# A change to a kernel

A Trainium2 kernel in Tile. Each change is traced through the code before it is run; then its result is given, and at the end why.

## The inputs

From the reference program:

~~~python
D_MODEL = 2048
BATCH = 1
SEQ = 256
DEPTH = 1
HEAD_DIM = 128
NSA_HEADS = 8
NSA_KV_HEADS = 2
CMP_LEN = 32
CMP_STRIDE = 16
CMP_HIDDEN = 2 * HEAD_DIM
SEL_BLOCK = 64
SEL_TOP_N = 16
NSA_WINDOW = 512
NSA_Q_CHUNK = 64
SWA_HEADS = 8
SWA_KV_HEADS = 2
SWA_WINDOW = 128
MOBA_HEADS = 8
MOBA_KV_HEADS = 2
MOBA_BLOCK = 256
MOBA_TOP_K = 3
MOBA_Q_CHUNK = 16
BAND_BLOCK = 128
N_BUCKETS = 32
BUCKET_MAX_DIST = 128
TOTAL_HEADS = NSA_HEADS + SWA_HEADS + MOBA_HEADS
N_BRANCHES = 3
MIX_WIDTH = NSA_HEADS * HEAD_DIM
D_FF = 4 * D_MODEL
RMS_EPS = 1e-6
NEG_INF = -1e30
FORCE_SCORE = 1e30
TINY = 1e-30
SPLIT_POINTS = tuple(int(v) for v in np.cumsum(SPLIT_SIZES)[:-1])
D_IN = sum(SPLIT_SIZES)
MEM_LEN = 256
EPS = 1e-6
POOL_WINDOWS = (2, 4, 8, 16)
POOL_GROUP_DIM = D_MODEL // 8
POOL_DIM = POOL_GROUP_DIM * len(POOL_WINDOWS)
HGRN_DK = 128
HGRN_DV = 128
HGRN_HEADS = D_MODEL // 256
HGRN_DIM = HGRN_HEADS * HGRN_DK
MIX_DIM = POOL_DIM + HGRN_DIM
IN_DIM = POOL_DIM + 4 * HGRN_DIM
def setup_inputs(seed=0):
    out = dict(first_inputs(seed))
    for name, value in second_inputs(seed + 1).items():
        if name != "x":
            out[name + "_2"] = value
    return out
def setup_inputs(seed=0):
    import zlib
    import numpy as np
    out = dict(_drawn_inputs(seed))
    spreads = {}
    factors = {'cmp_pos': 2.849,
     'swa_sinks': 8.0,
     'norm_mix': 7.232,
     'pool_scale_2': 3.863,
     'hgrn_norm_2': 8.0,
     'norm_xattn_2': 6.613,
     'norm_mem_2': 4.675,
     'norm_final_2': 7.973,
     'norm_mlp': 3.277,
     'norm_ffn_2': 8.0}
    for name, (base, spread) in spreads.items():
        noise = np.random.default_rng([zlib.crc32(name.encode()), seed]).standard_normal(out[name].shape)
        drawn = base * np.exp(spread * noise) if base else spread * noise
        out[name] = jnp.asarray(drawn.astype(out[name].dtype))
    for name, factor in factors.items():
        out[name] = (out[name] * factor).astype(out[name].dtype)
    return out
~~~

## The kernel

This version passes the check below. Parts that the changes do not touch are left out, as marked.

~~~python
import math
from contextlib import ExitStack
import numpy as np
import concourse.bass as bass
import concourse.tile as tile
from concourse import mybir
F32 = mybir.dt.float32
F32R = mybir.dt.float32r
I32 = mybir.dt.int32
U8 = mybir.dt.uint8
AF = mybir.ActivationFunctionType
ALU = mybir.AluOpType
AX = mybir.AxisListType
PSUM = bass.MemoryType.PSUM
DRAM = bass.MemoryType.DRAM
D = 2048
S = 256
P = 128
HD = 128
KK = 2
CB = 512
EPS = 1e-6
TINY = 1e-30
NEG = -1e30
N_LEVELS = 8
def _blocks(w, cols=None):
    w = np.asarray(w)
    k, n = w.shape
    w = w.reshape(k // (P * KK), KK, P, n // CB, CB)
    return np.ascontiguousarray(w.transpose(3, 0, 2, 1, 4))
def _col(v):
    v = np.asarray(v).reshape(-1)
    return np.ascontiguousarray(v.reshape(-1, P).T)
def _nat(x):
    return np.ascontiguousarray(np.asarray(x).reshape(2, P, -1).transpose(1, 0, 2))
def _trans(x):
    x = np.asarray(x).reshape(S, -1).T
    return np.ascontiguousarray(x.reshape(-1, P, S).transpose(1, 0, 2))
def _bucket(dist):
    n = np.maximum(dist, 0)
    ratio = np.log(np.maximum(n, 1).astype(np.float32) / np.float32(16)) / np.float32(math.log(8.0))
    large = np.minimum(16 + (ratio * np.float32(16)).astype(np.int32), 31)
    return np.where(n < 16, n, large)
# ... lines 44 to 73 left out
        same = (s[:, None] // (2 * w)) == (s[None, :] // (2 * w))
# ... lines 75 to 124 left out
        a["xw" + n] = _blocks(g["xattn_w" + n + "_2"][0])
    r = np.concatenate([g["router_group_2"][0], g["router_expert_2"][0]], axis=1)
    a["router"] = np.ascontiguousarray(r.reshape(16, P, 20).transpose(1, 0, 2))
    a["w_gate"] = np.stack([_blocks(g["w_gate_2"][0, e])[0] for e in range(16)])
    a["w_up"] = np.stack([_blocks(g["w_up_2"][0, e])[0] for e in range(16)])
    a["w_down"] = np.stack([_blocks(g["w_down_2"][0, e]) for e in range(16)])
    a.update(_constants())
    return a
class Operand:
    def __init__(self, alloc, kt, name, n=S):
        self.per = 1024 // n
        self.hi = [alloc([self.per, n], F32R, name + "h") for _ in range(kt // self.per)]
        self.lo = [alloc([self.per, n], F32R, name + "l") for _ in range(kt // self.per)]
    def at(self, k, ts):
        g, j = divmod(k, self.per)
        return self.hi[g][:, j, ts], self.lo[g][:, j, ts]
    def group(self, k0, n, ts):
        g, j = divmod(k0, self.per)
        return self.hi[g][:, j:j + n, ts], self.lo[g][:, j:j + n, ts]
def tile_model(ctx, tc, A, out, dbg=None, upto=99):
    nc = tc.nc
    sb = ctx.enter_context(tc.tile_pool(name="sb", bufs=1))
    ps = ctx.enter_context(tc.tile_pool(name="ps", bufs=1, space=PSUM))
    dr = ctx.enter_context(tc.tile_pool(name="dr", bufs=1, space=DRAM))
    V, SC, G, T = nc.vector, nc.scalar, nc.gpsimd, nc.tensor
    N_RAW, N_HI, N_LO, N_S4, N_S2 = 6, 4, 4, 29, 10
    N_GATHER = 4
    def s4(shape, dt=F32, name="s4"):
        return sb.tile([P] + shape, dt, tag="S4", bufs=N_S4, name=name)
    def s2(shape, dt=F32, name="s2"):
        assert int(np.prod(shape)) <= 512
        return sb.tile([P] + shape, dt, tag="S2", bufs=N_S2, name=name)
    def s1(shape, dt=F32, name="s1"):
        assert int(np.prod(shape)) <= 256
        return sb.tile([P] + shape, dt, tag="S1", bufs=4, name=name)
    def tiny(shape, dt=F32, name="tn", bufs=16):
        assert int(np.prod(shape)) <= 8
        return sb.tile([P] + shape, dt, tag="tiny", bufs=bufs, name=name)
    def keep(shape, name, dt=F32, p=P):
        return sb.tile([p] + shape, dt, tag="k_" + name, name=name)
    def const(name, eng=None, dt=F32):
        a = A[name]
        t = sb.tile(list(a.shape), dt, tag="k_" + name, name=name)
        (eng or nc.gpsimd).dma_start(t, a)
        return t
    def acc(name="acc"):
        return ps.tile([P, CB], F32, tag="acc", bufs=4, name=name)
    def misc(name="ms", dt=F32):
        return ps.tile([P, CB], dt, tag="ms", bufs=4, name=name)
    def bc(ap, n):
        return ap.unsqueeze(len(ap.shape)).to_broadcast(list(ap.shape) + [n])
    def row_all(name, off, n):
        a = A[name]
        return bass.AP(tensor=a.tensor, offset=a.offset + off, ap=[[0, P], [1, n]])
    def dump(name, ap):
        if dbg is not None and name in dbg:
            nc.sync.dma_start(dbg[name], ap)
    def wtile(src, shape, eng=None):
        raw = sb.tile([P] + shape, F32, tag="raw", bufs=N_RAW, name="raw")
        (eng or nc.sync).dma_start(raw, src)
        hi = sb.tile([P] + shape, F32R, tag="whi", bufs=N_HI, name="whi")
        SC.copy(hi, raw)
        lo = sb.tile([P] + shape, F32R, tag="wlo", bufs=N_LO, name="wlo")
        V.tensor_sub(lo, raw, hi.bitcast(F32))
        return hi, lo
    def mm3(o, x, wh, wl, first, last):
        xh, xl = x
        T.matmul(o, xh, wh, start=first, stop=False)
        T.matmul(o, xh, wl, start=False, stop=False)
        T.matmul(o, xl, wh, start=False, stop=last)
    TS = [slice(0, P), slice(P, 2 * P)]
    def dense_block(x, kt, src):
        p = [acc(), acc()]
        for kq in range(kt // KK):
            wh, wl = wtile(src[kq], [KK, CB])
            for k in range(KK):
                kk = kq * KK + k
                for t in range(2):
                    mm3(p[t], x.at(kk, TS[t]), wh[:, k], wl[:, k], kk == 0, kk == kt - 1)
        return p
    def split(dst, src, scale=None):
        h, l = dst
        if scale is None:
            SC.copy(h, src)
            V.tensor_sub(l, src, h.bitcast(F32))
        else:
            SC.mul(h, src, scale)
            V.scalar_tensor_tensor(l, src, scale, h.bitcast(F32), op0=ALU.mult, op1=ALU.subtract)
    def transposed(nat, n=4, mk=None):
        p = (mk or misc)("tp")
        for j in range(n):
            T.transpose(p[:, j * P:(j + 1) * P], nat[:, j * P:(j + 1) * P], ident)
        return p[:, :n * P].rearrange("p (j t) -> p j t", j=n)
    def operand(kt, name):
        return Operand(s4, kt, name)
    def norm_operand(dst, k0, t, nat, gain):
        p = transposed(nat)
        y = s2([4, P], name="gx")
        V.tensor_mul(y, p, bc(gain[:, k0:k0 + 4], P))
        split(dst.group(k0, 4, TS[t]), y)
    def sumsq(ss, t, j, src):
        sq = s2([CB], name="sq")
        SC.activation(sq, src, AF.Square, accum_out=ss[:, t, j:j + 1])
    def rstd_of(ss, n, name, m=2):
        v = keep([m], "rsv" + name)
        V.tensor_reduce(v, ss, op=ALU.add, axis=AX.X)
        return rstd_from(v, n, name, m)
    def rstd_from(v, n, name, m=2):
        r = keep([m], "rsr" + name)
        q = keep([m], "rsq" + name)
        V.tensor_scalar(v, v, 1.0 / n, EPS, op0=ALU.mult, op1=ALU.add)
        G.tensor_tensor(r, v, mhalf[:, 0:1].to_broadcast([P, m]), op=ALU.pow)
        V.tensor_mul(q, r, r)
        V.tensor_mul(q, q, v)
        V.tensor_scalar(q, q, -0.5, 1.5, op0=ALU.mult, op1=ALU.add)
        V.tensor_mul(r, r, q)
        return r
    def times(r, c, name):
        y = keep([r.shape[1]], name)
        V.tensor_scalar(y, r, c, None, op0=ALU.mult)
        return y
# ... lines 246 to 250 left out
    for c in range(4):
        cs = slice(4 * c, 4 * c + 4)
        xt = s4([4, S], name="xt")
        nc.sync.dma_start(xt, A["x_tr"][:, cs])
        V.tensor_mul(xt, xt, bc(gain1[:, cs], S))
        split(h1.group(4 * c, 4, slice(0, S)), xt)
    def gated(tiles, after):
        for tl in tiles:
            flat = tl.rearrange("p a b -> p (a b)") if len(tl.shape) == 3 else tl
            V.tensor_copy(flat[:, 0:1], after)
    def load_nat(name, eng, after=None):
        ts = []
        for nb in range(4):
            x = s4([2, CB], name="xn")
            if after is not None:
                gated([x], after)
            eng.dma_start(x, A[name][:, :, nb * CB:(nb + 1) * CB])
            ts.append(x)
        return ts
    def stats(tiles, name):
        ss = keep([2, 4], "ss" + name)
        for nb in range(4):
            for t in range(2):
                sumsq(ss, t, nb, tiles[nb][:, t])
        return rstd_of(ss, D, name)
    r1 = stats(load_nat("x_nat", nc.gpsimd), "n1")
    rq = times(r1, HD ** -0.5, "rq")
    rh = times(r1, 0.5, "rh")
    relb = const("rel_bias")
    oneh, mrow, brow = [s2([CB], name="b%d" % j) for j in range(3)]
    nc.gpsimd.dma_start(oneh[:32], A["c_onehot"])
    nc.gpsimd.dma_start(mrow[:24], A["c_maskrow"])
    pb = misc("pb")
    T.matmul(pb[:24, :], relb, oneh[:32], start=True, stop=True)
    V.tensor_add(brow[:24], pb[:24, :], mrow[:24])
    bdr = dr.tile([24, CB], F32, name="bdr")
    nc.gpsimd.dma_start(bdr, brow[:24])
    def bias_tile(h0, nh=4, j0=0, n=S, after=None):
        b = s4([nh, n], name="bias")
        if after is not None:
            gated([b], after)
        src = bass.AP(tensor=bdr.tensor, offset=bdr.offset + h0 * CB + 384 - j0 - n, ap=[[1, P], [CB, nh], [1, n]])
        nc.gpsimd.dma_start(b, src)
        return b
    def backward(b, h0, nh, c, n, step=1):
        base = b[:, h0, c:c + 1]
        return bass.AP(tensor=base.tensor, offset=base.offset,
                       ap=[list(base.ap[0]), [b.shape[2], nh], [-step, n]])
    def evac_nat(p, scale, mk=None):
        y = s2([CB], name="nat")
        SC.mul(y, p, scale)
        return y
    def block_T(p, dst, j0, scale):
        for t in range(2):
            tp = transposed(evac_nat(p[t], scale[:, t:t + 1]))
            V.tensor_copy(dst[:, j0:j0 + 4, TS[t]], tp)
    def evac_block(p, scale, name):
        y = s4([2, CB], name=name)
        for t in range(2):
            SC.mul(y[:, t], p[t], scale[:, t:t + 1])
        return y
    W = A["w_in"]
    akT = s4([4, S], name="akT")
    block_T(dense_block(h1, 16, W[0]), akT, 0, r1)
    def q_blocks(w, name):
        qs = []
        for j in range(2):
            q = s4([4, S], name=name)
            block_T(dense_block(h1, 16, w[j]), q, 0, rq)
            qs.append(q)
        return qs
    aqT = q_blocks(W[1:3], "aqT")
    acT = s4([4, S], name="acT")
    block_T(dense_block(h1, 16, W[3]), acT, 0, r1)
    av = evac_block(dense_block(h1, 16, W[4]), r1, "av")
    wag = s2([16, 24], name="wag")
    nc.gpsimd.dma_start(wag, A["w_agate"])
    wagh = s2([16, 24], F32R, name="wagh")
    wagl = s2([16, 24], F32R, name="wagl")
    split((wagh, wagl), wag)
    agate = keep([2, 24], "agate")
    for t in range(2):
        p = misc("pag")
        for k in range(16):
            mm3(p[:, :24], h1.at(k, TS[t]), wagh[:, k], wagl[:, k], k == 0, k == 15)
        SC.activation(agate[:, t], p[:, :24], AF.Tanh, scale=rh[:, t:t + 1])
    V.tensor_scalar(agate, agate, 0.5, 0.5, op0=ALU.mult, op1=ALU.add)
    posT = const("pos_tr")
    w2 = s2([2, 2, P], name="cmp_w2")
    nc.gpsimd.dma_start(w2, A["cmp_w2"])
    hm = const("c_headmask")
    cmask = const("c_cmpmask")
    kcm = keep([2, 15], "kcm")
    Vz = s4([8, P], name="Vz")
    for ty in range(2):
# ... lines 346 to 351 left out
        for half in range(2):
# ... lines 353 to 356 left out
            V.tensor_sub(s[:, :, 32:62], kp[:, ls], s[:, :, 0:30].bitcast(F32))
            st.append(s)
        pc = acc("pc")
        for lq in range(8):
# ... lines 361 to 373 left out
        V.scalar_tensor_tensor(z1[:30], z2[:30], 1.0, z0[:30], op0=ALU.add, op1=ALU.mult)
        pt = misc("pt")
        for k in range(2):
            T.transpose(pt[:, k * 32:k * 32 + 30], z1[:30, k * P:(k + 1) * P], ident[:30, :30])
        zT = s2([2, 30], name="zT")
        V.tensor_copy(zT, pt[:, 0:64].rearrange("p (k c) -> p k c", k=2)[:, :, :30])
        po = misc("po")
        if ty == 0:
            for k in range(2):
                T.matmul(po[:, :30], w2[:, 0, k], zT[:, k], start=k == 0, stop=k == 1)
            V.tensor_scalar(kcm.rearrange("p a b -> p (a b)"), po[:, :30], 0.5, None, op0=ALU.mult)
        else:
            ze = s2([2, 8, 16], name="ze")
            V.memset(ze, 0.0)
            for k in range(2):
                for kv in range(2):
                    src = zT[:, k, kv * 15:(kv + 1) * 15].unsqueeze(1).to_broadcast([P, 4, 15])
                    V.tensor_copy(ze[:, k, kv * 4:(kv + 1) * 4, 0:15], src)
            for k in range(2):
                T.matmul(po[:, :P], ze[:, k].rearrange("p a b -> p (a b)"), w2[:, 1, k], start=k == 0, stop=k == 1)
            V.tensor_mul(Vz, po[:, :P].unsqueeze(1).to_broadcast([P, 8, P]), bc(hm, P))
    def probs(qT, h0, kT, bias, t, gate=None, sink=None):
        nh = 4 if t == 0 else 2
        nk = P * (t + 1)
        Ps = []
        for b in range(4 // nh):
            hl = b * nh
            hh = h0 + hl
            sp = misc("sp")
            sv = sp.rearrange("p (h k) -> p h k", h=nh)
            for j in range(nh):
                T.matmul(sv[:, j], qT[:, hl + j, TS[t]], kT[:, :nk], start=True, stop=True)
            L = s2([nh, nk], name="L")
            V.tensor_add(L, sv, backward(bias, hl, nh, nk - 1, nk))
            nm = tiny([nh], name="nm")
            V.tensor_reduce(nm, L, op=ALU.max, axis=AX.X, negate=True)
            if sink is not None:
                V.tensor_tensor(nm, nm, sink[0][:, hh:hh + nh], op=ALU.min)
            sm = tiny([nh], name="sm")
            for j in range(nh):
                SC.activation(L[:, j], L[:, j], AF.Exp, bias=nm[:, j:j + 1], accum_out=sm[:, j:j + 1])
            if sink is not None:
                e = tiny([nh], name="es")
                V.tensor_add(e, sink[1][:, hh:hh + nh], nm)
                SC.activation(e, e, AF.Exp)
                V.tensor_add(sm, sm, e)
            V.tensor_scalar(sm, sm, TINY, None, op0=ALU.max)
            V.reciprocal(sm, sm)
            if gate is not None:
                V.tensor_mul(sm, sm, gate[:, hh:hh + nh])
            V.tensor_mul(L, L, bc(sm, nk))
            Ps.append(L)
        pt = s4([t + 1, CB], name="PT")
        for kb in range(t + 1):
            tp = misc("tp")
            for j in range(4):
                T.transpose(tp[:, j * P:(j + 1) * P], Ps[j // nh][:, j % nh, kb * P:(kb + 1) * P], ident)
            SC.copy(pt[:, kb], tp)
        return pt
    def pv(o, pt, v, t, first, last):
        for kb in range(t + 1):
            T.matmul(o, v[:, kb], pt[:, kb], start=first and kb == 0, stop=last and kb == t)
    def as4(p):
        return p.rearrange("p (j t) -> p j t", j=4)
    biases = [bias_tile(0), bias_tile(4)]
    bias_far = bias_tile(0, 8, S, P)
    bra = operand(8, "bra")
    ptc = s2([2, P], name="ptc")
    for t in range(2):
        sp = misc("spc")
        sv = sp[:, :P].rearrange("p (h c) -> p h c", h=8)
        for h in range(8):
            T.matmul(sv[:, h, :15], aqT[h // 4][:, h % 4, TS[t]], kcm[:, h // 4], start=True, stop=True)
        L = s2([8, 16], name="Lc")
        V.memset(L, 0.0)
        Lv = L[:, :, :15]
        c0, near = (96, 7) if t == 0 else (224, 15)
        for kv in range(2):
# ... lines 452 to 456 left out
        V.tensor_reduce(nm, Lv, op=ALU.max, axis=AX.X)
# ... lines 458 to 461 left out
        V.tensor_reduce(sm, Lv, op=ALU.add, axis=AX.X)
        V.tensor_scalar(sm, sm, TINY, None, op0=ALU.max)
        V.reciprocal(sm, sm)
        V.tensor_mul(sm, sm, agate[:, t, 0:24:3])
        V.tensor_mul(Lv, Lv, bc(sm, 15))
        tp = misc("tpc")
        T.transpose(tp[:, :P], L.rearrange("p a b -> p (a b)"), ident)
        V.tensor_copy(ptc[:, t], tp[:, :P])
    for kv in range(2):
        h0 = 4 * kv
        for t in range(2):
            psel = probs(aqT[kv], h0, akT[:, kv], biases[kv], t, gate=agate[:, t, 1:24:3])
            pwin = probs(aqT[kv], h0, akT[:, 2 + kv], biases[kv], t, gate=agate[:, t, 2:24:3])
            o = misc("o")
            pv(o, psel, av[:, :, kv * P:(kv + 1) * P], t, True, False)
            pv(o, pwin, av[:, :, 256 + kv * P:256 + (kv + 1) * P], t, False, False)
            for j in range(4):
                T.matmul(o[:, j * P:(j + 1) * P], Vz[:, h0 + j], ptc[:, t], start=False, stop=j == 3)
            split(bra.group(h0, 4, TS[t]), as4(o))
    if dbg and "bra" in dbg:
        dump_op(nc, dbg["bra"], bra)
    if upto <= 1:
        return
    snk = keep([8], "snk")
    nc.gpsimd.dma_start(snk, row_all("sinks", 0, 8))
    nsnk = keep([8], "nsnk")
    V.tensor_scalar(nsnk, snk, -1.0, None, op0=ALU.mult)
    def plain_branch(w, h_off, name, sink=None):
        p = dense_block(h1, 16, w[0])
        kT = s4([2, S], name=name + "kT")
        v = s4([2, S], name=name + "v")
        for t in range(2):
            y = s2([S], name="nat")
            SC.mul(y, p[t][:, :S], r1[:, t:t + 1])
            SC.mul(v[:, t], p[t][:, S:], r1[:, t:t + 1])
            V.tensor_copy(kT[:, :, TS[t]], transposed(y, 2))
        qT = q_blocks(w[1:3], name + "q")
        op = operand(8, name)
        for kv in range(2):
            bias = bias_tile(h_off + 4 * kv, after=qT[kv][:, 0, 0:1])
            for t in range(2):
                pp = probs(qT[kv], 4 * kv, kT[:, kv], bias, t, sink=sink)
                o = misc("o")
                pv(o, pp, v[:, :, kv * P:(kv + 1) * P], t, True, True)
                split(op.group(4 * kv, 4, TS[t]), as4(o))
        return op
    brb = plain_branch(W[5:8], 8, "brb", sink=(nsnk, snk))
    brc = plain_branch(W[8:11], 16, "brc")
    for n, op in (("brb", brb), ("brc", brc)):
        if dbg and n in dbg:
            dump_op(nc, dbg[n], op)
    if upto <= 2:
        return
    mixed = [s4([2, CB], name="mixed") for _ in range(4)]
    mixT = None
    for m, op in enumerate((bra, brb, brc)):
        if m == 2:
            mixT = operand(16, "mixT")
        for nb in range(4):
            pg = dense_block(h1, 16, W[11 + 4 * m + nb])
            gate = []
            for t in range(2):
                g = s2([CB], name="mg")
                SC.activation(g, pg[t], AF.Tanh, scale=rh[:, t:t + 1])
                gate.append(g)
            py = dense_block(op, 8, A["w_branch"][m, nb])
            for t in range(2):
# ... lines 529 to 533 left out
                if m == 2:
                    split(mixT.group(4 * nb, 4, TS[t]), transposed(mixed[nb][:, t]), 0.5)
    if dbg and "mixT" in dbg:
        dump_op(nc, dbg["mixT"], mixT)
    if upto <= 3:
        return
    gain2 = const("norm_mlp")
    x = load_nat("x_nat", nc.gpsimd, mixed[0][:, 0, 0:1])
    h2 = operand(16, "h2")
    def residual_block(nb, p, ss, h, gain):
        for t in range(2):
            V.tensor_add(x[nb][:, t], x[nb][:, t], p[t])
            finish_block(nb, t, ss, h, gain)
    def finish_block(nb, t, ss, h, gain):
        sumsq(ss, t, nb, x[nb][:, t])
        norm_operand(h, 4 * nb, t, x[nb][:, t], gain)
    def dump_x(name):
        if dbg and name in dbg:
            for nb in range(4):
                nc.sync.dma_start(dbg[name][:, :, nb * CB:(nb + 1) * CB], x[nb])
    ss2 = keep([2, 4], "ss2")
    for nb in range(4):
# ... lines 556 to 560 left out
    def mlp_in(c):
        hid = operand(16, "hid")
        for nb in range(4):
            p = dense_block(h2, 16, A["w_mlp_in"][4 * c + nb])
            for t in range(2):
                y = s2([CB], name="hn")
                SC.activation(y, p[t], AF.Relu, scale=r2[:, t:t + 1])
                V.tensor_mul(y, y, y)
                split(hid.group(4 * nb, 4, TS[t]), transposed(y))
        return hid
    gain3 = const("norm_mix_2")
# ... lines 572 to 574 left out
    for c in range(4):
        if c < 3:
            hids.append(mlp_in(c + 1))
        if c == 3:
            h3 = operand(16, "h3")
        for nb in range(4):
            if c == 3:
                gf = s2([CB], name="gf")
                gated([gf], hids[3].hi[nb].bitcast(F32)[:, 0, 0:1])
                nc.gpsimd.dma_start(gf, row_all("norm_final_row", nb * CB, CB))
            p = dense_block(hids[c], 16, A["w_mlp_out"][c, nb])
            for t in range(2):
                xt = x[nb][:, t]
                V.tensor_add(xt, xt, p[t])
                if c == 3:
                    sumsq(ssa, t, nb, xt)
                    V.tensor_mul(xt, xt, gf)
                    sumsq(ssb, t, nb, xt)
                    norm_operand(h3, 4 * nb, t, xt, gain3)
    ra = rstd_of(ssa, D, "na")
    vb = keep([2], "vb")
    V.tensor_reduce(vb, ssb, op=ALU.add, axis=AX.X)
# ... lines 597 to 603 left out
    W = A["w_in_2"]
# ... lines 605 to 609 left out
    for dst, k0 in ((lev, 0), (lev8, 8)):
        n = dst.shape[1]
        raw = s4([n, P], name="levraw")
        gated([raw], rab[:, 0:1])
        nc.gpsimd.dma_start(raw, A["c_levels"][:, k0:k0 + n])
        SC.copy(dst, raw)
    lmask = keep([N_LEVELS, P], "lmask", U8)
    lmf = s4([N_LEVELS, P], name="lmf")
    gated([lmf], rab[:, 0:1])
    nc.gpsimd.dma_start(lmf, A["c_levelmask"])
    V.tensor_copy(lmask, lmf)
    hgn = keep([P], "hgn")
    nc.gpsimd.dma_start(hgn, row_all("hgrn_norm_2", 0, P))
    mixT2 = operand(16, "mixT2")
    def hgrn_half(hb):
        l0, d, lm = [s2([CB], name="lb%d" % j) for j in range(3)]
        gated([l0, d], rab[:, 0:1])
        nc.gpsimd.dma_start(l0, row_all("hgrn_lb", hb * CB, CB))
        nc.gpsimd.dma_start(d, row_all("hgrn_lb", 1024 + hb * CB, CB))
        V.tensor_sub(d, d, l0)
        V.scalar_tensor_tensor(l0, d, -1.0, d, op0=ALU.mult, op1=ALU.max)
        SC.activation(l0, l0, AF.Exp, scale=-1.0)
        SC.activation(l0, l0, AF.Ln, bias=one)
        V.scalar_tensor_tensor(l0, d, 0.0, l0, op0=ALU.max, op1=ALU.add)
        V.tensor_sub(lm, d, l0)
        def b2(ap):
            return ap.unsqueeze(1).to_broadcast([P, 2, CB])
# ... lines 637 to 642 left out
        V.scalar_tensor_tensor(a, f, 0.0, a, op0=ALU.min, op1=ALU.subtract)
# ... lines 644 to 650 left out
        V.scalar_tensor_tensor(a, a, 0.0, b, op0=ALU.max, op1=ALU.add)
        V.tensor_sub(a, a, b2(l0))
        lf = (s4([2, CB], F32R, name="lfh"), s4([2, CB], F32R, name="lfl"))
        split(lf, a)
        def silu2(p, name):
            y = s4([2, CB], name=name)
            for t in range(2):
                th = s2([CB], name="th")
                SC.activation(th, p[t], AF.Tanh, scale=rab_h[:, t:t + 1])
                SC.mul(y[:, t], p[t], rab[:, t:t + 1])
                V.scalar_tensor_tensor(y[:, t], th, 1.0, y[:, t], op0=ALU.add, op1=ALU.mult)
            return y
# ... lines 663 to 673 left out
        for h in range(4):
# ... lines 675 to 678 left out
            for t in range(2):
                E = s4([8, P], name="E")
                for half in range(2):
                    pl = misc("pl")
                    lv = lev8 if t == 1 and half == 0 else lev[:, 4 * half:4 * half + 4]
                    T.matmul(pl, lf[0][:, t, hd], lv, start=True, stop=False)
# ... lines 685 to 688 left out
                for l in range(1, N_LEVELS):
# ... lines 690 to 692 left out
                    V.tensor_mul(ev[:, :, 1], ev[:, :, 1], qv[:, :, 1])
                E0.append(E)
                for half in range(2):
                    sp = misc("hs")
                    for j in range(4):
                        l = 4 * half + j
                        lhs, rhs = (kt, qt) if l == 0 else (E[:, l], E[:, l])
                        T.matmul(sp[:, j * P:(j + 1) * P], lhs, rhs, start=True, stop=True)
                    for j in range(4):
                        V.copy_predicated(sc[:, t], lmask[:, 4 * half + j], sp[:, j * P:(j + 1) * P])
            sp = misc("ho")
            T.matmul(sp[:, :P], E0[0][:, 0], E0[1][:, 0], start=True, stop=True)
            V.tensor_copy(sc[:, 2], sp[:, :P])
            po = misc("o")
            T.matmul(po[:, 0:P], sc[:, 0], v[:, 0, hd], start=True, stop=True)
            T.matmul(po[:, P:2 * P], sc[:, 1], v[:, 1, hd], start=True, stop=False)
# ... lines 709 to 711 left out
        for t in range(2):
# ... lines 713 to 718 left out
            V.tensor_mul(o2[t], o2[t], bc(r, P))
            split(mixT2.group(8 + 4 * hb, 4, TS[t]), transposed(o2[t].rearrange("p a b -> p (a b)")), 0.5)
    for hb in range(2):
        hgrn_half(hb)
    u = [evac_block(dense_block(h3, 16, W[8 + j]), rab, "u") for j in range(2)]
    pws = keep([8], "pws")
    nc.gpsimd.dma_start(pws, A["pool_scale_2"])
    for g in range(4):
        band = s2([2, S], name="band")
        pw = s2([2, S], name="pw")
        gated([band, pw], u[g // 2][:, 0, 0:1])
        nc.gpsimd.dma_start(band, A["c_band"][:, :, g])
        nc.gpsimd.dma_start(pw, A["pool_w"][:, g])
        pp = misc("pp")
        for c in range(2):
            cc = 2 * (g % 2) + c
# ... lines 735 to 738 left out
        V.tensor_copy(pT.rearrange("p a b -> p (a b)"), pp)
        po = misc("po")
        for dd in range(2):
            for c in range(2):
                T.matmul(po[:, dd * S:(dd + 1) * S], pw[:, c, dd * P:(dd + 1) * P], pT[:, c], start=c == 0, stop=c == 1)
        for dd in range(2):
            k = 2 * g + dd
            h, l = mixT2.at(k, slice(0, S))
            split((h, l), po[:, dd * S:(dd + 1) * S], pws[:, k:k + 1])
    if dbg and "mixT2" in dbg:
        dump_op(nc, dbg["mixT2"], mixT2)
# ... lines 750 to 754 left out
    for nb in range(4):
# ... lines 756 to 766 left out
    for c in range(4):
        mt, mn = s4([4, S], name="mt"), s4([2, CB], name="mn")
        gated([mt, mn], mixT2.lo[3].bitcast(F32)[:, 0, 0:1])
        nc.gpsimd.dma_start(mn, A["mem_nat"][:, :, c * CB:(c + 1) * CB])
        nc.gpsimd.dma_start(mt, A["mem_tr"][:, 4 * c:4 * c + 4])
        V.tensor_mul(mt, mt, bc(gm[:, 4 * c:4 * c + 4], S))
        split(memh.group(4 * c, 4, slice(0, S)), mt)
        for t in range(2):
            sumsq(ssm, t, c, mn[:, t])
# ... lines 776 to 778 left out
    for j in range(4):
# ... lines 780 to 783 left out
        block_T(dense_block(h5, 16, A["xwq"][j]), qT, 0, r5q)
        sp = misc("xs")
        for t in range(2):
            for k in range(4):
# ... lines 788 to 790 left out
        V.tensor_reduce(nm, sv, op=ALU.max, axis=AX.X, negate=True)
        L = s2([2, S], name="xL")
        for t in range(2):
            SC.activation(L[:, t], sv[:, t], AF.Exp, bias=nm[:, t:t + 1], accum_out=sm[:, t:t + 1])
        V.reciprocal(sm, sm)
        V.tensor_mul(L, L, bc(sm, S))
        tp = misc("tp")
        for mb in range(2):
            for t in range(2):
                T.transpose(tp[:, mb * S + t * P:mb * S + (t + 1) * P], L[:, t, mb * P:(mb + 1) * P], ident)
        pT = s2([2, S], name="xPT")
        V.tensor_copy(pT.rearrange("p a b -> p (a b)"), tp)
        for b in range(2):
            po = misc("xo")
            for dd in range(2):
                d0 = (2 * b + dd) * P
                for mb in range(2):
                    T.matmul(po[:, dd * S:(dd + 1) * S], v[:, mb, d0:d0 + P], pT[:, mb], start=mb == 0, stop=mb == 1)
            split(oT.group(4 * j + 2 * b, 2, slice(0, S)), po.rearrange("p (a b) -> p a b", a=2))
    gain6 = const("norm_ffn_col")
    wr = s2([16, 20], name="wr")
    gated([wr], oT.hi[0].bitcast(F32)[:, 0, 0:1])
    nc.gpsimd.dma_start(wr, A["router"])
    ss6 = keep([2, 4], "ss6")
    hn = []
    prt = [misc("prt%d" % t) for t in range(2)]
    for nb in range(4):
        p = dense_block(oT, 16, A["xwo"][nb])
        gr = s2([CB], name="gr")
        gated([gr], oT.hi[nb].bitcast(F32)[:, 0, 0:1])
        nc.gpsimd.dma_start(gr, row_all("norm_ffn_2_row", nb * CB, CB))
        hn.append((s4([2, CB], F32R, name="hnh"), s4([2, CB], F32R, name="hnl")))
        for t in range(2):
            xt = x[nb][:, t]
            V.tensor_add(xt, xt, p[t])
            sumsq(ss6, t, nb, xt)
            y = s2([4, P], name="gx")
            V.tensor_mul(y, transposed(xt), bc(gain6[:, 4 * nb:4 * nb + 4], P))
            yn = s2([CB], name="gn")
            V.tensor_mul(yn, xt, gr)
            split((hn[nb][0][:, t], hn[nb][1][:, t]), yn)
            for j in range(4):
                k = 4 * nb + j
                T.matmul(prt[t][:, :20], y[:, j], wr[:, k], start=k == 0, stop=k == 15)
    r6 = rstd_of(ss6, D, "n6")
    dump_x("x4")
    if upto <= 8:
        return
    def small(shape, name):
        return keep(shape, "rt_" + name)
    down4 = const("c_down4")
    before = const("c_before")
    iota = const("c_iota")
    ones = keep([P], "ones")
    V.memset(ones, 1.0)
    dn = down4.unsqueeze(1).to_broadcast([P, 2, 4])
    def first_max(z, name):
        m = small([2], name + "m")
        V.tensor_reduce(m, z, op=ALU.max, axis=AX.X)
        o = small([2, 4], name + "o")
        V.tensor_tensor(o, z, bc(m, 4), op=ALU.is_equal)
        V.tensor_mul(o, o, dn)
        f = small([2], name + "f")
        V.tensor_reduce(f, o, op=ALU.max, axis=AX.X)
        V.tensor_tensor(o, o, bc(f, 4), op=ALU.is_equal)
        return m, o
    lg = small([2, 20], "lg")
    for t in range(2):
        V.tensor_scalar(lg[:, t], prt[t][:, :20], r6[:, t:t + 1], None, op0=ALU.mult)
    gm4, gs4 = small([2], "gm"), small([2], "gs")
# ... lines 861 to 864 left out
    V.tensor_reduce(gs4, pg, op=ALU.add, axis=AX.X)
    V.reciprocal(gs4, gs4)
    V.tensor_mul(pg, pg, bc(gs4, 4))
    ptop, oh = first_max(pg, "g")
    le = small([2, 4, 4], "le")
    V.tensor_mul(le, lg[:, :, 4:20].rearrange("p t (g e) -> p t g e", g=4), bc(oh, 4))
    sel = small([2, 4], "sel")
    V.tensor_reduce(sel, le.rearrange("p t g e -> p t e g"), op=ALU.add, axis=AX.X)
    v1, oh1 = first_max(sel, "a")
    V.scalar_tensor_tensor(sel, oh1, NEG, sel, op0=ALU.mult, op1=ALU.add)
    v2, oh2 = first_max(sel, "b")
    e2, w1 = small([2], "e2"), small([2], "w1")
    V.tensor_sub(e2, v2, v1)
    SC.activation(e2, e2, AF.Exp)
    V.tensor_scalar(w1, e2, 1.0, None, op0=ALU.add)
    V.reciprocal(w1, w1)
    V.tensor_mul(w1, w1, ptop)
    r6h, r62 = times(r6, 0.5, "r6h"), small([2], "r62")
    V.tensor_mul(r62, r6, r6h)
    V.tensor_mul(w1, w1, r62)
    V.tensor_mul(e2, e2, w1)
    comb = small([2, 5], "comb")
    V.tensor_mul(oh1, oh1, bc(w1, 4))
    V.tensor_mul(oh2, oh2, bc(e2, 4))
    V.tensor_add(comb[:, :, 0:4], oh1, oh2)
    V.tensor_copy(comb[:, :, 4], r6h)
    pr = misc("pr")
    T.matmul(pr[:, 0:4], before, oh[:, 0], start=True, stop=True)
    T.matmul(pr[:, 4:8], before, oh[:, 1], start=True, stop=False)
    T.matmul(pr[:, 4:8], ones, oh[:, 0], start=False, stop=True)
    T.matmul(pr[:, 8:12], ones, oh[:, 0], start=True, stop=False)
    T.matmul(pr[:, 8:12], ones, oh[:, 1], start=False, stop=True)
    rk4, rank = small([2, 4], "rk4"), small([2], "rank")
    V.tensor_mul(rk4, pr[:, 0:8].rearrange("p (t g) -> p t g", t=2), oh)
    V.tensor_reduce(rank, rk4, op=ALU.add, axis=AX.X)
    def gather(slot0, members):
        n = len(members)
        N = n * P
        sel = [(s2 if n <= 4 else s4)([n, P], F32R, name="Pm") for _ in range(2)]
        for t in range(2):
            for m, member in enumerate(members):
                V.tensor_scalar(sel[t][:, m], iota[:, slot0:slot0 + P], rank[:, t:t + 1], member[:, t],
                                op0=ALU.is_equal, op1=ALU.mult)
        per = 1024 // N
        hi = [s4([per, N], F32R, name="hgh") for _ in range(16 // per)]
        lo = [s4([per, N], F32R, name="hgl") for _ in range(16 // per)]
        kb = CB // N
        for k0 in range(0, 16, kb):
            for part, op in ((0, hi), (1, lo)):
                pg = acc("pg")
                for j in range(kb):
                    b, c = divmod(k0 + j, 4)
                    for t in range(2):
                        T.matmul(pg[:, j * N:(j + 1) * N], hn[b][part][:, t, c * P:(c + 1) * P],
                                 sel[t].rearrange("p a b -> p (a b)"), start=t == 0, stop=t == 1)
                dst = op[k0 // per][:, k0 % per:k0 % per + kb].rearrange("p a b -> p (a b)")
                if part == 0:
                    SC.copy(dst, pg)
                else:
                    V.tensor_copy(dst, pg)
        got = []
        for m in range(n):
            tp = acc("tp")
            for t in range(2):
                T.transpose(tp[:, TS[t]], sel[t][:, m].bitcast(F32), ident)
            back = s1([2, P], F32R, name="back")
            V.tensor_copy(back.rearrange("p a b -> p (a b)"), tp[:, :S])
            pc = acc("pc")
            for t in range(2):
                T.matmul(pc[:, :5], sel[t][:, m].bitcast(F32), comb[:, t], start=t == 0, stop=t == 1)
            cs = tiny([5], name="cs")
            V.tensor_copy(cs, pc[:, :5])
            ms = slice(m * P, (m + 1) * P)
            got.append((lambda k, ms=ms: (hi[k // per][:, k % per, ms], lo[k // per][:, k % per, ms]), cs, back))
        return got
    def experts(hg, cs, back, weights, last=False):
        ya = [misc("ya") for _ in range(4)]
        for e in range(4):
            wg, wu, wd, eng = weights(e)
            pp = []
            for w in (wg, wu):
                p = acc("gu")
                for kq in range(8):
                    wh, wl = wtile(w[kq], [KK, CB], eng)
                    for k in range(KK):
                        kk = kq * KK + k
                        mm3(p, hg(kk), wh[:, k], wl[:, k], kk == 0, kk == 15)
                pp.append(p)
            sg, hid = s2([CB], name="sg"), s2([CB], name="hid")
            SC.activation(sg, pp[0], AF.Tanh, scale=cs[:, 4:5])
            V.scalar_tensor_tensor(hid, sg, 1.0, pp[0], op0=ALU.add, op1=ALU.mult)
            V.scalar_tensor_tensor(hid, hid, cs[:, e:e + 1], pp[1], op0=ALU.mult, op1=ALU.mult)
            hh, hl = s2([4, P], F32R, name="hh"), s2([4, P], F32R, name="hl")
            split((hh, hl), transposed(hid, 4, acc))
            for nb in range(4):
                for kq in range(2):
                    wh, wl = wtile(wd[nb, kq], [KK, CB], eng)
                    for k in range(KK):
                        kk = kq * KK + k
                        mm3(ya[nb], (hh[:, kk], hl[:, kk]), wh[:, k], wl[:, k],
                            e == 0 and kk == 0, e == 3 and kk == 3)
        for nb in range(4):
            yh, yl = s2([CB], F32R, name="yh"), s2([CB], F32R, name="yl")
            split((yh, yl), ya[nb])
            for t in range(2):
                po = acc("un")
                T.matmul(po, back[:, t], yh, start=True, stop=False)
                T.matmul(po, back[:, t], yl, start=False, stop=True)
                V.tensor_add(x[nb][:, t], x[nb][:, t], po)
    def static(g):
        return lambda e: (A["w_gate"][4 * g + e], A["w_up"][4 * g + e], A["w_down"][4 * g + e], nc.sync)
    for g0 in range(0, 4, N_GATHER):
        got = gather(0, [oh[:, :, g:g + 1] for g in range(g0, g0 + N_GATHER)])
        for g in range(g0, g0 + N_GATHER):
            experts(*got[g - g0], static(g))
    late = got[-1][1][:, 0:1]
    over, osum = small([4], "over"), small([2], "osum")
    V.tensor_scalar(over, pr[:, 8:12], 128.0, None, op0=ALU.is_gt)
    V.tensor_reduce(osum[:, 0:1], over, op=ALU.add, axis=AX.X)
    gi = small([4], "gi")
    V.tensor_scalar(gi, down4, -1.0, 4.0, op0=ALU.mult, op1=ALU.add)
    V.tensor_mul(gi, gi, over)
    V.tensor_reduce(osum[:, 1:2], gi, op=ALU.add, axis=AX.X)
    oint = keep([2], "rt_oint", I32)
    V.tensor_copy(oint, osum)
    mem4, member = small([2, 4], "mem4"), small([2, 1], "member")
    V.tensor_mul(mem4, oh, over.unsqueeze(1).to_broadcast([P, 2, 4]))
    V.tensor_reduce(member[:, :, 0], mem4, op=ALU.add, axis=AX.X)
    any_over = nc.values_load(oint[0:1, 0:1], min_val=0, max_val=1)
    which = nc.values_load(oint[0:1, 1:2], engines=(mybir.EngineType.Activation,), min_val=0, max_val=3)
    with tc.If(any_over > 0):
        def dyn(name, e):
            w = A[name][bass.ds(which * 4 + e, 1)]
            return w.rearrange("a b c p k n -> (a b) c p k n") if len(w.shape) == 6 else w.rearrange(
                "a b p k n -> (a b) p k n")
        got = gather(P, [member])
        experts(*got[0], lambda e: (dyn("w_gate", e), dyn("w_up", e), dyn("w_down", e), nc.scalar))
    dump_x("x5")
    ss7 = keep([2, 4], "ss7")
    for nb in range(4):
        for t in range(2):
            sumsq(ss7, t, nb, x[nb][:, t])
    r7 = rstd_of(ss7, D, "n7")
    for nb in range(4):
        gr = s2([CB], name="gr")
        gated([gr], late)
        nc.gpsimd.dma_start(gr, row_all("norm_final_2_row", nb * CB, CB))
        for t in range(2):
            xt = x[nb][:, t]
            V.scalar_tensor_tensor(xt, xt, r7[:, t:t + 1], gr, op0=ALU.mult, op1=ALU.mult)
            nc.sync.dma_start(out[TS[t], nb * CB:(nb + 1) * CB], xt)
def dump_op(nc, dst, op):
    n = len(op.hi)
    for g in range(n):
        nc.sync.dma_start(dst[0, :, g * op.per:(g + 1) * op.per], op.hi[g].bitcast(F32))
        nc.sync.dma_start(dst[1, :, g * op.per:(g + 1) * op.per], op.lo[g].bitcast(F32))
def _launch(inputs, build):
    import concourse.bacc as _bacc
    import concourse.tile as _tile
    from concourse.bass_utils import run_bass_kernel_spmd as _run
    arrays = {f"in_{k}": v for k, v in _prepare(inputs).items()}
    nc = _bacc.Bacc("TRN2", target_bir_lowering=False, num_devices=1)
    A = {k[3:]: nc.dram_tensor(k, v.shape, mybir.dt.from_np(v.dtype), kind="ExternalInput").ap()
         for k, v in arrays.items()}
    out = nc.dram_tensor("out", (S, D), F32, kind="ExternalOutput").ap()
    with _tile.TileContext(nc) as tc, ExitStack() as ctx:
        tile_model(ctx, tc, A, out)
    r = _run(nc, [arrays], core_ids=[0])
    return r.results[0]["out"].reshape(1, S, D)
def kernel(**inputs):
    return _launch(inputs, tile_model)
~~~

## The check

Each version is built for the chip and then run in the instruction-level simulator with its race detector on. The run must end, and the outputs must be finite and agree with the reference within bounds. A version can fail by a data race, a semaphore race, a deadlock, NaN or inf, wrong values, a read of memory that it has not written, or a refusal by the build. The simulator fills memory that was never written with NaN and refuses most reads of bytes that still belong to an earlier tile. Tile gives a tile its slot at its first write; tiles of one tag take their slots in the order in which the code first writes them, while other ready work may be reordered; a deadlock over slots is found when the kernel is built.

## Change 1, to the kernel above

~~~diff
--- before.py
+++ after.py
@@ -147,13 +147,16 @@
     ps = ctx.enter_context(tc.tile_pool(name="ps", bufs=1, space=PSUM))
     dr = ctx.enter_context(tc.tile_pool(name="dr", bufs=1, space=DRAM))
     V, SC, G, T = nc.vector, nc.scalar, nc.gpsimd, nc.tensor
-    N_RAW, N_HI, N_LO, N_S4, N_S2 = 6, 4, 4, 29, 10
+    N_RAW, N_HI, N_LO, N_S4, N_S2 = 6, 4, 4, 24, 6
+    N_L = 6
     N_GATHER = 4
     def s4(shape, dt=F32, name="s4"):
         return sb.tile([P] + shape, dt, tag="S4", bufs=N_S4, name=name)
     def s2(shape, dt=F32, name="s2"):
         assert int(np.prod(shape)) <= 512
         return sb.tile([P] + shape, dt, tag="S2", bufs=N_S2, name=name)
+    def own(tag, bufs, shape, dt=F32):
+        return sb.tile([P] + shape, dt, tag=tag, bufs=bufs, name=tag)
     def s1(shape, dt=F32, name="s1"):
         assert int(np.prod(shape)) <= 256
         return sb.tile([P] + shape, dt, tag="S1", bufs=4, name=name)
@@ -297,7 +300,7 @@
         return bass.AP(tensor=base.tensor, offset=base.offset,
                        ap=[list(base.ap[0]), [b.shape[2], nh], [-step, n]])
     def evac_nat(p, scale, mk=None):
-        y = s2([CB], name="nat")
+        y = own("nat", 3, [CB])
         SC.mul(y, p, scale)
         return y
     def block_T(p, dst, j0, scale):
@@ -403,7 +406,7 @@
             sv = sp.rearrange("p (h k) -> p h k", h=nh)
             for j in range(nh):
                 T.matmul(sv[:, j], qT[:, hl + j, TS[t]], kT[:, :nk], start=True, stop=True)
-            L = s2([nh, nk], name="L")
+            L = own("L", N_L, [nh, nk])
             V.tensor_add(L, sv, backward(bias, hl, nh, nk - 1, nk))
             nm = tiny([nh], name="nm")
             V.tensor_reduce(nm, L, op=ALU.max, axis=AX.X, negate=True)
@@ -423,7 +426,7 @@
                 V.tensor_mul(sm, sm, gate[:, hh:hh + nh])
             V.tensor_mul(L, L, bc(sm, nk))
             Ps.append(L)
-        pt = s4([t + 1, CB], name="PT")
+        pt = own("PT", 3, [2, CB])[:, :t + 1]
         for kb in range(t + 1):
             tp = misc("tp")
             for j in range(4):
@@ -491,7 +494,7 @@
         kT = s4([2, S], name=name + "kT")
         v = s4([2, S], name=name + "v")
         for t in range(2):
-            y = s2([S], name="nat")
+            y = own("nat", 3, [CB])[:, :S]
             SC.mul(y, p[t][:, :S], r1[:, t:t + 1])
             SC.mul(v[:, t], p[t][:, S:], r1[:, t:t + 1])
             V.tensor_copy(kT[:, :, TS[t]], transposed(y, 2))
~~~

### Trace

1. The hunks, in order.
   - Counts: tag S4 goes from 29 to 24 slots, tag S2 from 10 to 6, and `N_L = 6` is new.
   - `own(tag, bufs, shape)` is a new helper giving a tag its own slots.
   - `evac_nat`: `y` moves from S2 to tag `nat`, 3 slots of [512].
   - `probs`: `L` moves from S2 to tag `L`, 6 slots of [nh, nk].
   - `probs`: `pt` moves from S4 to tag `PT`, 3 slots of [2, 512], viewed as `[:, :t + 1]`.
   - `plain_branch`: `y` moves to tag `nat`, viewed as `[:, :S]`.

2. Space. S4 was 29 × 4096 = 118784 bytes and S2 was 10 × 2048 = 20480, together 139264. The new sum is 98304 + 12288 + nat 6144 + L 12288 + PT 12288 = 141312, a growth of 2048 bytes. `raw`, `whi` and `wlo` take 14 × 4096 = 57344, S1 4096, tiny about 512, so the large tags reach 203264. The Trainium skill's SBUF page gives about 208 KiB usable, leaving about 9500 bytes for the `keep` tiles. Printed keeps with 128 or more columns are `lmask` 1024, `hgn` 512, `iota` at least 1024, `before` 512 and `ones` 512, with `ident` probably 512. Many small ones follow. The allocations of `lev` and `lev8` are left out, so the total cannot be formed. This stays a modest risk of refusal.

3. Tag `nat`. In `block_T` each `y` is written by `SC.mul(y, p, scale)` and read by four transposes. Only then does it die, so three slots turn over freely. In `plain_branch`, `transposed(y, 2)` reads columns 0 to 255, exactly what `SC.mul(y, p[t][:, :S], ...)` writes. No unwritten byte is read.

4. Tag `L`. For t = 0, nh = 4 and nk = 128: one tile of 512. For t = 1, nh = 2 and nk = 256: two tiles of 512 in `Ps`. Two `probs` calls can hold at most four, within six. `V.tensor_add(L, sv, ...)` writes the whole tile before the reduce.

5. Tag `PT`. `psel` and `pwin` are live together until `pv`, so two of three slots are used. For t = 0 only half 0 is written by `SC.copy(pt[:, kb], tp)`, and `pv` reads `pt[:, kb]` for kb = 0 only. The `pt` tiles are F32 in SBUF, as earlier, and legal for ScalarE and TensorE.

6. S2 at six slots, in the printed parts. In the router loop the live tiles are `wr`, `gr`, `sq`, `gx` and `gn`, which is five. In `experts` the set `sg`, `hid`, `hh`, `hl` is four, beside the two `Pm` tiles of `gather`, which are S2 for n = 4 because `(s2 if n <= 4 else s4)`. The `Pm` tiles die once the transposes and `pc` matmuls of `gather` have run. No shortage shows. `hgrn_half` is partly left out, so its S2 count is not judged.

7. S4 in the attention part. A 16-tile operand has `per = 4`, hence 4 hi + 4 lo = 8 slots; an 8-tile operand takes 4. In the first attention: `h1` 8, `akT` 1, `aqT` 2, `av` 1, `Vz` 1, biases 3, `bra` 4, together 20. In `brc` at kv = 1: `h1` 8, `bra` 4, `brb` 4, `kT`, `v` and one `q` 3, bias 1, `brc` 4, together 24. This fits exactly, the first `q` and bias having been released.

8. S4 in the mix. At m = 0: `h1` 8, three branches 12, `mixed` 4, together 24. At m = 2: `h1` 8, `brc` 4, `mixed` 4, `mixT` 8, together 24. Both fit with no spare slot.

9. S4 in the MLP. `hids.append(mlp_in(c + 1))` precedes the use of `hids[c]`: `h2` 8, `x` 4, `hid` 8 + 8 is 28. Is that a deadlock? At c = 0 the second hid gets slots for nb = 0 and 1, then nb = 2 blocks at its `split`. The transposes of nb = 2 and 3 hold four `ms` banks, while their `acc` tiles and `hn` tiles are released. The blocks `dense_block(hids[0], ...)` need only `acc`, weights and `x`, so they may go ahead, after which `hids[0]` is released. Because other ready work may be reordered, the printed lines do not force a cycle here.

10. S4 in cross attention. `x` 4, `h5` 8 and `memh` 8 give 20. With `oT` 2 after j = 0, and `kT`, `v`, `qT` at j = 1, the demand would be 25. Lines 780 to 783 are left out, so the place where `kT` and `v` are made is not known. This count is suggestive only.

11. S4 in `gather(0, ...)`, all printed. `N_GATHER = 4`, so `n = 4` and `N = 4 * P = 512`. Then `per = 1024 // N = 2`, and `hi = [s4([per, N], ...) for _ in range(16 // per)]` makes 8 tiles, `lo` another 8: 16 slots. What else is live?
   - `hn` is 4 pairs, 8 tiles. The later `got = gather(P, [member])` inside `tc.If(any_over > 0)` reads them again, so none is released.
   - `x` is 4 tiles, read and written by `V.tensor_add(x[nb][:, t], x[nb][:, t], po)` and by the final norm.
   
   The demand is 8 + 4 + 16 = 28 against 24. The old 29 covered it.

12. Running that loop. `kb = CB // N = 1`, so k0 runs 0 to 15, writing `hi[k0 // 2]` then `lo[k0 // 2]`. The pairs at k0 = 0, 2, 4, 6, 8 and 10 take 12 slots, and with 12 held all 24 are in use. At k0 = 12 the first write, `SC.copy(dst, pg)` into `hi[6]`, needs a 25th.

13. Can reordering free one, as in step 9? A `hi` or `lo` tile is released after its last read in `experts`, by `mm3(p, hg(kk), ...)`. The member g = 3 reads every tile last. Its `gu` group must pass kk = 12 to 15, and those need `hi[6]`, `lo[6]`, `hi[7]` and `lo[7]`, which are not written. Even the first `gu` group of g = 0 cannot finish. `hn` waits for the conditional gather, whose own `hgh` tiles come later in tag order. `x` waits for the expert outputs. Nothing can release an S4 slot, so the cycle is closed on every schedule, and it is found at build.

14. Forecast. The renamed tiles of steps 3 to 5 are sound. The demand of 28 S4 tiles against 24 in `gather` is certain from printed lines, and cross attention may jam even earlier in the same manner. The space risk of step 2 is a lesser possibility. The expected first failure is a slot deadlock.

Verdict before the run: it deadlocks (chance of passing: 3 in 100).

### Result

The version deadlocked.

~~~text
DeadlockException: Deadlock detected!
Tile xqT_15981 (needed by I-16135, InstTensorCopy from kernel.py::309) is waiting for a slot of tag 'S4' of pool 'sb' (bufs=24); all of that tag's slots are held by h5h_14374, h5h_14375, h5h_14376, h5h_14377, h5l_14378, h5l_14379, h5l_14380, h5l_14381, memhh_15075, memhh_15076, memhh_15077, memhh_15078, memhl_15079, memhl_15080, memhl_15081, memhl_15082, oTh_15148, oTl_15152, xkT_15669, xn_5845, xn_5848, xn_5851, xn_5854, xv_15978.
Tile nat_16649 (needed by I-16650, InstActivation from kernel.py::304) is waiting for a slot of tag 'nat' (without tag= or offset=, a tile's tag is its name) of pool 'sb' (bufs=3); all of that tag's slots are held by nat_16329, nat_16337, nat_16641.
Tile acc_16697 (needed by I-16707, InstMatmult from kernel.py::195) is waiting for a slot of tag 'acc' (without tag= or offset=, a tile's tag is its name) of pool 'ps' (bufs=4); all of that tag's slots are held by acc_16345, acc_16346, acc_16496, acc_16696.
Tile whi_16772 (needed by I-16773, InstTensorCopy from kernel.py::189) is waiting for a slot of tag 'whi' (without tag= or offset=, a tile's tag is its name) of pool 'sb' (bufs=4); all of that tag's slots are held by whi_16700, whi_16718, whi_16736, whi_16754.
Tile raw_16896 (needed by I-16897, InstDMACopy from kernel.py::187) is waiting for a slot of tag 'raw' (without tag= or offset=, a tile's tag is its name) of pool 'sb' (bufs=6); all of that tag's slots are held by raw_16770, raw_16788, raw_16806, raw_16824, raw_16860, raw_16878.
If the tiles on a line above must be live at the same time, raise bufs= for their tag or give some of them another tag.
  line 1038, in kernel: return _launch(inputs, tile_model)
  line 1033, in _launch: with _tile.TileContext(nc) as tc, ExitStack() as ctx:
~~~

## Trying a fix

Step 10's count is confirmed: `xqT_15981` is its 25th S4 tile against `bufs=24`, and the `nat`, `acc`, `whi` and `raw` lines queue behind it. At j = 2 the demand likely reaches 27. Step 11's 28 remains, so 27 slots, paid for elsewhere, need a smaller gather too.

~~~diff
--- before.py
+++ after.py
@@ -148,7 +148,7 @@
     dr = ctx.enter_context(tc.tile_pool(name="dr", bufs=1, space=DRAM))
     V, SC, G, T = nc.vector, nc.scalar, nc.gpsimd, nc.tensor
-    N_RAW, N_HI, N_LO, N_S4, N_S2 = 6, 4, 4, 24, 6
-    N_L = 6
-    N_GATHER = 4
+    N_RAW, N_HI, N_LO, N_S4, N_S2 = 6, 4, 4, 27, 6
+    N_L = 2
+    N_GATHER = 2
     def s4(shape, dt=F32, name="s4"):
         return sb.tile([P] + shape, dt, tag="S4", bufs=N_S4, name=name)
@@ -301,5 +301,5 @@
                        ap=[list(base.ap[0]), [b.shape[2], nh], [-step, n]])
     def evac_nat(p, scale, mk=None):
-        y = own("nat", 3, [CB])
+        y = own("nat", 2, [CB])
         SC.mul(y, p, scale)
         return y
@@ -427,5 +427,5 @@
             V.tensor_mul(L, L, bc(sm, nk))
             Ps.append(L)
-        pt = own("PT", 3, [2, CB])[:, :t + 1]
+        pt = own("PT", 2, [2, CB])[:, :t + 1]
         for kb in range(t + 1):
             tp = misc("tp")
@@ -495,5 +495,5 @@
         v = s4([2, S], name=name + "v")
         for t in range(2):
-            y = own("nat", 3, [CB])[:, :S]
+            y = own("nat", 2, [CB])[:, :S]
             SC.mul(y, p[t][:, :S], r1[:, t:t + 1])
             SC.mul(v[:, t], p[t][:, S:], r1[:, t:t + 1])
~~~

Cross attention should fit in 27: at j = 3 `memh` is likely dead before `xv` is written. Two groups per gather need 8 tiles beside `hn` and `x`, 20 in all. The tags S4, S2, `nat`, `L` and `PT` sum to 139264 bytes, the total before the change. Two `L` and two `PT` slots just cover one `probs` call and one `pv` pair. The left-out lines and the six S2 slots later on are the remaining risk. Chance of passing: 83 in 100.

The patched version passed the check.

The run passes: 27 slots with gathers of two groups suffice. No hunk ran alone, and the patched version was not run on a chip. The 27 at j = 2 and the death of `memh` at j = 3 were guesses at left-out lines. It cures the shortage, but gives up part of the change: `N_L` falls to 2, so two `probs` calls at t = 1 cannot both hold their `L` tiles, `nat` and `PT` fall to two slots each, and S4 gets back three of its five cut slots. It also gives up the four-group `gather`, which the kernel had before the change.

## Why change 1 failed

The deciding rule is that a tile takes its slot at its first write and keeps it until its last use is done. At the stop no holder can go: later trips still read the operands (for `memh` this is inferred, as its reads are on left-out lines), the `xwo` loop reads `oT` and `x`, and the two per-trip tiles wait for the very tile that has no slot. The 29 slots protected these lines before the change.

On a chip. The build stops while the instructions are being ordered, so no program exists and nothing reaches a chip.

The trace in hindsight. Deadlock on S4 was right, but the place ranked as certain was `gather`, and the build stopped earlier, in cross attention. Step 10 had the exact count and called it "suggestive only", because the lines that make `kT` and `v` are left out; the message names both tiles, `xkT` and `xv`, as holders. Steps 11 to 13 recount correctly, but that jam was not run. The patched version avoids it by gathering two groups at a time. The result settles step 9, as no `hid` tile is a holder. Step 2's space doubt did not stop the build first.

To carry over. When a change cuts the `bufs` of a shared tag, recount every phase that used that tag, including those whose lines it leaves untouched, at the point where the most tiles of that tag must be live together; here that includes whole operands, a partly written output and per-trip tiles. Then ask which holder could be released without the waiting tile.
